# Gate-row broadcast matmuls of the fox and mLSTM heads moved to float32r with a high/low split

A Trainium2 kernel in raw Bass, reviewed for correctness before it was run.

## The reference

~~~python
import jax
import jax.numpy as jnp
from jax import lax
import numpy as np
D_MODEL = 2048
BATCH = 1
SEQ = 256
DEPTH = 2
CHUNK = 64
Q_BLOCK = 128
EPS = 1e-6
M_HEADS = 4
M_DQK = 128
M_DV = 256
F_HEADS = 8
F_DH = 128
G_HEADS = 4
G_DK = 256
G_DV = 512
G_RANK = 16
G_TAU = 16.0
D_FF = 5632
CONV_W = 3
N_EVEN = (DEPTH + 1) // 2
N_ODD = DEPTH // 2
EVEN_SIZES = (M_HEADS * M_DQK, M_HEADS * M_DQK, M_HEADS * M_DV, M_HEADS * M_DV, 2 * M_HEADS,
              F_HEADS * F_DH, F_HEADS * F_DH, F_HEADS * F_DH, F_HEADS)
EVEN_IN = sum(EVEN_SIZES)
EVEN_OUT = M_HEADS * M_DV + F_HEADS * F_DH
ODD_SIZES = (G_HEADS * G_DK, G_HEADS * G_DK, G_HEADS * G_DV, G_HEADS * G_DV, G_RANK)
ODD_IN = sum(ODD_SIZES)
ODD_OUT = G_HEADS * G_DV
kernel_name = "hybrid_mlstm_fox_gla_convffn_block"
def _split(u, sizes):
    return jnp.split(u, np.cumsum(sizes)[:-1].tolist(), axis=-1)
def rms_norm(x, w):
    xf = x.astype(jnp.float32)
    y = xf * lax.rsqrt(jnp.mean(xf * xf, axis=-1, keepdims=True) + EPS)
    return (y * w.astype(jnp.float32)).astype(x.dtype)
def _to_chunks(a):
    b, t, h = a.shape[:3]
    a = a.reshape((b, t // CHUNK, CHUNK, h) + a.shape[3:])
    return jnp.moveaxis(a, (1, 3), (0, 2))
def _from_chunks(a):
    a = jnp.moveaxis(a, (0, 2), (1, 3))
    b, nc, l, h = a.shape[:4]
    return a.reshape((b, nc * l, h) + a.shape[4:])
def mlstm(q, k, v, i_pre, f_pre):
    b, t, h, dk = q.shape
    dv = v.shape[-1]
    f32 = jnp.float32
    qc = _to_chunks(q.astype(f32) * dk ** -0.5)
    kc = _to_chunks(k.astype(f32))
    vc = _to_chunks(v.astype(f32))
    lfc = _to_chunks(jax.nn.log_sigmoid(f_pre.astype(f32)))
    igc = _to_chunks(i_pre.astype(f32))
    causal = jnp.tril(jnp.ones((CHUNK, CHUNK), dtype=bool))
    def step(carry, inp):
        c_st, n_st, m_st = carry
        qb, kb, vb, lf, ig = inp
        cum = jnp.cumsum(lf, axis=-1)
        dmat = cum[..., :, None] - cum[..., None, :] + ig[..., None, :]
        dmat = jnp.where(causal, dmat, -jnp.inf)
        inter = cum + m_st[..., None]
        m_t = jnp.maximum(inter, jnp.max(dmat, axis=-1))
        s = jnp.einsum("bhtd,bhsd->bhts", qb, kb) * jnp.exp(dmat - m_t[..., None])
        g = jnp.exp(inter - m_t)
        num = (jnp.einsum("bhts,bhsv->bhtv", s, vb)
               + g[..., None] * jnp.einsum("bhtd,bhdv->bhtv", qb, c_st))
        den = jnp.sum(s, axis=-1) + g * jnp.einsum("bhtd,bhd->bht", qb, n_st)
        h_out = num / jnp.maximum(jnp.abs(den), jnp.exp(-m_t))[..., None]
        last = cum[..., -1]
        dec = last[..., None] - cum + ig
        m_new = jnp.maximum(last + m_st, jnp.max(dec, axis=-1))
        ws = jnp.exp(dec - m_new[..., None])
        gs = jnp.exp(last + m_st - m_new)
        c_new = gs[..., None, None] * c_st + jnp.einsum("bhs,bhsd,bhsv->bhdv", ws, kb, vb)
        n_new = gs[..., None] * n_st + jnp.einsum("bhs,bhsd->bhd", ws, kb)
        return (c_new, n_new, m_new), h_out
    init = (jnp.zeros((b, h, dk, dv), f32), jnp.zeros((b, h, dk), f32), jnp.zeros((b, h), f32))
    _, hs = lax.scan(step, init, (qc, kc, vc, lfc, igc))
    return _from_chunks(hs)
def forgetting_attention(q, k, v, f_pre):
    b, t, h, d = q.shape
    cum = jnp.cumsum(jax.nn.log_sigmoid(f_pre.astype(jnp.float32)), axis=1).transpose(0, 2, 1)
    nb = t // Q_BLOCK
    q_blocks = q.reshape(b, nb, Q_BLOCK, h, d).transpose(1, 0, 2, 3, 4)
    cum_blocks = cum.reshape(b, h, nb, Q_BLOCK).transpose(2, 0, 1, 3)
    starts = jnp.arange(nb, dtype=jnp.int32) * Q_BLOCK
    key_pos = jnp.arange(t, dtype=jnp.int32)
    scale = d ** -0.5
    def one_block(args):
        qi, cum_i, start = args
        logits = jnp.einsum("bqhd,bkhd->bhqk", qi, k, preferred_element_type=jnp.float32) * scale
        logits = logits + (cum_i[..., :, None] - cum[..., None, :])
        q_pos = start + jnp.arange(Q_BLOCK, dtype=jnp.int32)
        logits = jnp.where(q_pos[:, None] >= key_pos[None, :], logits, -jnp.inf)
        p = jax.nn.softmax(logits, axis=-1)
        return jnp.einsum("bhqk,bkhd->bqhd", p.astype(v.dtype), v)
    out = lax.map(one_block, (q_blocks, cum_blocks, starts))
    return out.transpose(1, 0, 2, 3, 4).reshape(b, t, h, d)
def gla(q, k, v, log_a):
    b, t, h, dk = q.shape
    dv = v.shape[-1]
    f32 = jnp.float32
    qc = _to_chunks(q.astype(f32) * dk ** -0.5)
    kc = _to_chunks(k.astype(f32))
    vc = _to_chunks(v.astype(f32))
    lac = _to_chunks(log_a.astype(f32))
    causal = jnp.tril(jnp.ones((CHUNK, CHUNK), dtype=bool))[:, :, None]
    def step(s_st, inp):
        qb, kb, vb, la = inp
        cum = jnp.cumsum(la, axis=2)
        diff = cum[:, :, :, None, :] - cum[:, :, None, :, :]
        decay = jnp.exp(jnp.where(causal, diff, -jnp.inf))
        attn = jnp.einsum("bhtd,bhsd,bhtsd->bhts", qb, kb, decay)
        o = (jnp.einsum("bhts,bhsv->bhtv", attn, vb)
             + jnp.einsum("bhtd,bhdv->bhtv", qb * jnp.exp(cum), s_st))
        last = cum[:, :, -1:, :]
        s_new = (jnp.exp(last[:, :, 0, :])[..., None] * s_st
                 + jnp.einsum("bhsd,bhsv->bhdv", kb * jnp.exp(last - cum), vb))
        return s_new, o
    _, os_ = lax.scan(step, jnp.zeros((b, h, dk, dv), f32), (qc, kc, vc, lac))
    return _from_chunks(os_)
def even_mixer(h, w_in, m_gate_b, m_norm_w, fox_f_b, w_out):
    b, t, _ = h.shape
    u = h @ w_in
    mq, mk, mv, mo, mg, fq, fk, fv, ff = _split(u, EVEN_SIZES)
    mg = mg + m_gate_b
    hm = mlstm(mq.reshape(b, t, M_HEADS, M_DQK), mk.reshape(b, t, M_HEADS, M_DQK),
               mv.reshape(b, t, M_HEADS, M_DV), mg[..., :M_HEADS], mg[..., M_HEADS:])
    hm = rms_norm(hm.astype(h.dtype), m_norm_w.reshape(M_HEADS, M_DV))
    hm = hm * jax.nn.sigmoid(mo).reshape(b, t, M_HEADS, M_DV)
    hf = forgetting_attention(fq.reshape(b, t, F_HEADS, F_DH), fk.reshape(b, t, F_HEADS, F_DH),
                              fv.reshape(b, t, F_HEADS, F_DH), ff + fox_f_b)
    y = jnp.concatenate([hm.reshape(b, t, -1), hf.reshape(b, t, -1)], axis=-1)
    return y @ w_out
def odd_mixer(h, w_in, a_w2, a_b, g_norm_w, w_out):
    b, t, _ = h.shape
    u = h @ w_in
    gq, gk, gv, gr, ga = _split(u, ODD_SIZES)
    log_a = jax.nn.log_sigmoid((ga @ a_w2 + a_b).astype(jnp.float32)) / G_TAU
    o = gla(gq.reshape(b, t, G_HEADS, G_DK), gk.reshape(b, t, G_HEADS, G_DK),
            gv.reshape(b, t, G_HEADS, G_DV), log_a.reshape(b, t, G_HEADS, G_DK))
    o = rms_norm(o.astype(h.dtype), g_norm_w.reshape(G_HEADS, G_DV))
    o = o * jax.nn.silu(gr).reshape(b, t, G_HEADS, G_DV)
    return o.reshape(b, t, -1) @ w_out
def conv_ffn(h, w_in, conv_w, conv_b, w_out):
    u = h @ w_in
    u = lax.conv_general_dilated(u, conv_w, window_strides=(1,), padding=((CONV_W - 1, 0),),
                                 dimension_numbers=("NWC", "WIO", "NWC"),
                                 feature_group_count=2 * D_FF) + conv_b
    a, g = jnp.split(u, 2, axis=-1)
    return (a * jax.nn.gelu(g, approximate=True)) @ w_out
def setup_inputs(seed: int = 0) -> dict:
    key = jax.random.key(seed)
    ks = jax.random.split(key, 24)
    nrm = jax.random.normal
    d = D_MODEL
    x = nrm(ks[0], (BATCH, SEQ, d), jnp.float32)
    c = nrm(ks[1], (BATCH, d), jnp.float32)
    ada_w = nrm(ks[2], (DEPTH, d, 6 * d), jnp.float32) * (0.5 * d ** -0.5)
    ada_b = 0.02 * nrm(ks[3], (DEPTH, 6 * d), jnp.float32)
    norm_w = 1.0 + 0.05 * nrm(ks[4], (DEPTH, 4, d), jnp.float32)
    even_in_w = nrm(ks[5], (N_EVEN, d, EVEN_IN), jnp.float32) * d ** -0.5
    i_b = 0.1 * nrm(ks[6], (N_EVEN, M_HEADS), jnp.float32)
    f_b = jnp.linspace(3.0, 6.0, M_HEADS)[None, :] + 0.1 * nrm(ks[7], (N_EVEN, M_HEADS), jnp.float32)
    m_gate_b = jnp.concatenate([i_b, f_b], axis=-1)
    m_norm_w = 1.0 + 0.05 * nrm(ks[8], (N_EVEN, M_HEADS * M_DV), jnp.float32)
    fox_f_b = jnp.linspace(1.0, 4.0, F_HEADS)[None, :] + 0.1 * nrm(ks[9], (N_EVEN, F_HEADS), jnp.float32)
    even_out_w = nrm(ks[10], (N_EVEN, EVEN_OUT, d), jnp.float32) * EVEN_OUT ** -0.5
    odd_in_w = nrm(ks[11], (N_ODD, d, ODD_IN), jnp.float32) * d ** -0.5
    gla_a_w2 = nrm(ks[12], (N_ODD, G_RANK, G_HEADS * G_DK), jnp.float32) * G_RANK ** -0.5
    gla_a_b = 0.1 * nrm(ks[13], (N_ODD, G_HEADS * G_DK), jnp.float32)
    gla_norm_w = 1.0 + 0.05 * nrm(ks[14], (N_ODD, G_HEADS * G_DV), jnp.float32)
    odd_out_w = nrm(ks[15], (N_ODD, ODD_OUT, d), jnp.float32) * ODD_OUT ** -0.5
    ffn_in_w = nrm(ks[16], (DEPTH, d, 2 * D_FF), jnp.float32) * d ** -0.5
    ffn_conv_w = nrm(ks[17], (DEPTH, CONV_W, 1, 2 * D_FF), jnp.float32) * CONV_W ** -0.5
    ffn_conv_b = 0.02 * nrm(ks[18], (DEPTH, 2 * D_FF), jnp.float32)
    ffn_out_w = nrm(ks[19], (DEPTH, D_FF, d), jnp.float32) * D_FF ** -0.5
    return {"x": x, "c": c, "ada_w": ada_w, "ada_b": ada_b, "norm_w": norm_w,
            "even_in_w": even_in_w, "m_gate_b": m_gate_b, "m_norm_w": m_norm_w,
            "fox_f_b": fox_f_b, "even_out_w": even_out_w, "odd_in_w": odd_in_w,
            "gla_a_w2": gla_a_w2, "gla_a_b": gla_a_b, "gla_norm_w": gla_norm_w,
            "odd_out_w": odd_out_w, "ffn_in_w": ffn_in_w, "ffn_conv_w": ffn_conv_w,
            "ffn_conv_b": ffn_conv_b, "ffn_out_w": ffn_out_w}
def reference(x, c, ada_w, ada_b, norm_w, even_in_w, m_gate_b, m_norm_w, fox_f_b, even_out_w,
              odd_in_w, gla_a_w2, gla_a_b, gla_norm_w, odd_out_w, ffn_in_w, ffn_conv_w,
              ffn_conv_b, ffn_out_w):
    cond = jax.nn.silu(c)
    for layer in range(DEPTH):
        mod = (cond @ ada_w[layer] + ada_b[layer])[:, None, :]
        sh_m, sc_m, g_m, sh_f, sc_f, g_f = jnp.split(mod, 6, axis=-1)
        h = rms_norm(x, norm_w[layer, 0]) * (1.0 + sc_m) + sh_m
        j = layer // 2
        if layer % 2 == 0:
            y = even_mixer(h, even_in_w[j], m_gate_b[j], m_norm_w[j], fox_f_b[j], even_out_w[j])
        else:
            y = odd_mixer(h, odd_in_w[j], gla_a_w2[j], gla_a_b[j], gla_norm_w[j], odd_out_w[j])
        x = x + g_m * rms_norm(y, norm_w[layer, 1])
        h = rms_norm(x, norm_w[layer, 2]) * (1.0 + sc_f) + sh_f
        y = conv_ffn(h, ffn_in_w[layer], ffn_conv_w[layer], ffn_conv_b[layer], ffn_out_w[layer])
        x = x + g_f * rms_norm(y, norm_w[layer, 3])
    return x
_drawn_inputs = setup_inputs
def setup_inputs(seed=0):
    import zlib
    import numpy as np
    out = dict(_drawn_inputs(seed))
    spreads = {}
    factors = {'m_norm_w': 4.709, 'gla_a_b': 3.974, 'gla_norm_w': 3.87, 'ffn_conv_b': 3.638}
    for name, (base, spread) in spreads.items():
        noise = np.random.default_rng([zlib.crc32(name.encode()), seed]).standard_normal(out[name].shape)
        drawn = base * np.exp(spread * noise) if base else spread * noise
        out[name] = jnp.asarray(drawn.astype(out[name].dtype))
    for name, factor in factors.items():
        out[name] = (out[name] * factor).astype(out[name].dtype)
    return out
~~~

## The kernel before

This version passed the check below.

Parts that the change does not touch are left out, as marked.

~~~python
from contextlib import ExitStack
import numpy as np
import concourse.bass as bass
from concourse import mybir
F32 = mybir.dt.float32
F32R = mybir.dt.float32r
U8 = mybir.dt.uint8
ALU = mybir.AluOpType
ACT = mybir.ActivationFunctionType
AX_X = mybir.AxisListType.X
P = 128
T = 256
TB = T // P
D = 2048
DK = D // P
EPS = 1e-6
LAYERS = 2
M_HEADS, M_DQK, M_DV = 4, 128, 256
F_HEADS, F_DH = 8, 128
G_HEADS, G_DK, G_DV, G_RANK, G_TAU = 4, 256, 512, 16, 16.0
D_FF = 5632
CONV_W = 3
GATES = 16
UNIT = DK * P
RAW_SLOTS, SPLIT_SLOTS = 4, 2
PIECE = 1024
PIECES = D // P * (D // PIECE)
SECTIONS = 6 * LAYERS
ADA_SLOTS, EARLY_SLOTS = 2, 4
HEAD_SLOTS = 8
HEAD_USES = DK // RAW_SLOTS
FF_GROUPS = (16, 16, 12)
LEVELS = 8
NEG = -1e30
class Phase:
    def __init__(self, kind, layer, bodies, units, ada, group=0, dest=0, side=None, side0=0):
        self.kind, self.layer, self.bodies, self.units, self.ada = kind, layer, bodies, units, ada
        self.group, self.dest, self.side, self.side0 = group, dest, side, side0
        self.per_body = sum(ada)
# ... lines 40 to 61 left out
MQ, MK, MO, FQ, FK = 0, 4, 8, 16, 24
GQ, GK, GR = 0, 8, 16
# ... lines 64 to 95 left out
PHASES, UNITS = plan()
X_PIECES = ((0, 0, 1024), (0, 1024, 1024), (1, 0, 1024), (1, 1024, 512), (1, 1536, 512))
S_Y, S_X = 16, 24
S_R, S_RHO, S_EPS, S_WARM = 64, 66, 68, 69
CHUNKS = D // 512
PAUSE = next(ph for ph in PHASES if ph.side == "gla").a0
EARLY_END = next(ph for ph in PHASES if ph.side == "mlstm").a0
# ... lines 103 to 110 left out
V_ADAB = 0
V_NORM = V_ADAB + SECTIONS * DK
V_MNORM = V_NORM + LAYERS * 4 * DK
V_GNORM = V_MNORM + M_HEADS * M_DV // P
V_AB = V_GNORM + G_HEADS * G_DV // P
V_GATEB = V_AB + G_HEADS * G_DK // P
V_COEF = V_GATEB + 1
V_CONV = V_COEF + M_HEADS + F_HEADS
FF_TILES = 2 * D_FF // P
V_END = V_CONV + LAYERS * FF_TILES * (CONV_W + 1)
V_AT = 32 * T
REGION = V_AT + TB * D
OWN = {("ff_up", None): 8, ("columns", "fox"): 4, ("values", "fox"): 8, ("columns", "mlstm"): 14,
# ... lines 124 to 156 left out
def program(nc, w_dram, head_dram, ada_dram, c_dram, vec_dram, x_dram, ident_dram, causal_dram, blocks_dram, w2_dram, row_dram,
            out_dram):
    with ExitStack() as ctx:
        def sb(name, shape, dt=F32):
            return ctx.enter_context(nc.sbuf_tensor(name, shape, dt))
        def sem(name):
            return ctx.enter_context(nc.semaphore(name))
        def flat(ap):
            return ap.rearrange("p a t -> p (a t)")
        def split2(ap, b=TB):
            return ap.rearrange("p (b c) -> p b c", b=b)
        region_at = -(-nc.sbuf_base // 32) * 32
# ... lines 169 to 172 left out
        act = sb("act", [P, DK, 2 * T], F32R)
        raw = sb("raw", [P, RAW_SLOTS, UNIT])
        hi = sb("hi", [P, SPLIT_SLOTS, UNIT], F32R)
        lo = sb("lo", [P, SPLIT_SLOTS, UNIT], F32R)
        piece = sb("piece", [P, ADA_SLOTS, PIECE])
        cond = sb("cond", [P, D])
        part = sb("part", [P, 2 * PIECES])
        vec = sb("vec", [P, V_END])
        mod = sb("mod", [P, SECTIONS, DK])
        alpha = sb("alpha", [P, DK])
        gamma = sb("gamma", [P, DK])
        ident = sb("ident", [P, P])
        ones = sb("ones", [P, T])
        causal = sb("causal", [P, TB, T])
        blocks = sb("blocks", [P, LEVELS, P], U8)
        gates = sb("gates", [GATES, T])
        extra = sb("extra", [P, 4 * T])
        stat = sb("stat", [P, 72])
        yf = flat(y[:, :, :])
        yt = split2(yf)
        values = split2(region[:, V_AT:REGION])
        conv_a, conv_g, gelu_g, ff_m = (split2(region[:, V_AT + k * 2 * T:V_AT + (k + 1) * 2 * T], 2)
                                        for k in range(4))
        ff_sum = extra[:, 0:T]
        diag = split2(region[:, V_AT:V_AT + T])
        zeros = region[0:1, V_AT + 5 * T:V_AT + 7 * T]
        junk = region[:, V_AT + T:V_AT + 5 * T]
        gamma_rows = region[0:DK, V_AT + 7 * T:V_AT + 7 * T + P]
        gamma_row = region[:, V_AT + 8 * T:V_AT + 16 * T]
        pieces = [piece[:, 0, :], piece[:, 1, :], yf[:, 0:PIECE], yf[:, PIECE:2 * PIECE]]
        gate_t1 = region[0:GATES, MO * T:(MO + 1) * T]
        gate_t2 = region[0:GATES, (MO + 1) * T:(MO + 2) * T]
        gate_rows = extra[0:GATES, 0:T]
        def row(k):
            return extra[0:GATES, (1 + k) * T:(2 + k) * T]
        def row_twice(k):
            return extra[:, (1 + k) * T:(2 + k) * T].unsqueeze(1).broadcast_to([P, TB, T])
        def fox_part(k, a, b):
            return region[:, (MO + 4 * k + a) * T:(MO + 4 * k + b) * T]
        def fox_q(k):
            return fox_part(k, 0, 1)
        def fox_v(k):
            return split2(fox_part(k, 1, 2))
        def fox_l(k):
            return split2(fox_part(k, 2, 4))
        def m_part(k, a, b):
            return region[:, (FQ + 5 * k + a) * T:(FQ + 5 * k + b) * T]
        def m_q(k):
            return m_part(k, 0, 1)
        def m_v(k):
            return split2(m_part(k, 1, 3))
        def m_l(k):
            return split2(m_part(k, 3, 5))
# ... lines 226 to 238 left out
        bank = [ctx.enter_context(nc.psum_tensor(f"bank{k}", [P, 512], F32)) for k in range(8)]
# ... lines 240 to 274 left out
        s_hh = sem("act_hi_ready")
        s_act = sem("act_ready")
        s_row_out = sem("gamma_row_stored")
        s_row = sem("gamma_row_ready")
        s_gamma = sem("gamma_ready")
        s_gt = sem("gamma_transposed")
        s_rows = sem("gamma_rows_ready")
        s_alpha = sem("alpha_ready")
        s_x = sem("x_updated")
        s_gelu = sem("gelu_ready")
        s_mul = sem("ff_product_ready")
        s_mh = sem("mid_hi_ready")
        s_mid = sem("mid_ready")
        s_store = sem("stored")
        names = ("masks_ready", "gate_abs_exp", "gate_log_ready", "gate_rows_ready",
                 "gate_transposed", "gate_columns_ready", "fox_queries_staged", "fox_values_staged",
                 "fox_row_ready", "fox_scores_ready", "fox_inverse_ready", "fox_max_ready", "fox_exp_ready", "fox_weights_ready",
                 "fox_transposed", "fox_weights_staged", "fox_attended", "fox_stored",
                 "mlstm_queries_staged", "mlstm_values_staged", "mlstm_row_ready", "mlstm_scores_ready",
                 "mlstm_max_ready", "mlstm_exp_ready", "mlstm_weights_ready", "mlstm_transposed",
                 "mlstm_weights_staged", "mlstm_attended", "mlstm_squares_ready", "mlstm_squares_summed",
                 "mlstm_stored", "loaded_a_w2", "gla_values_staged", "gla_gate_projected",
                 "gla_gate_log_steps", "gla_decays_ready", "gla_head_staged", "gla_level_exponents",
                 "gla_level_decays", "gla_level_scaled", "gla_level_product", "gla_level_used",
                 "gla_attended", "gla_squares_ready", "gla_squares_summed", "gla_mean_ready",
                 "gla_root_ready", "gla_rstd_ready", "gla_stored", "output_gate_ready", "gated",
                 "gated_hi_ready", "gated_lo_ready")
        s = {k: sem(k) for k in names}
        block = ctx.enter_context(nc.Block())
        def unit(ph, i, j):
            return ph.n0 + i * ph.units + j
# ... lines 306 to 308 left out
        def _(sp):
            sp.dma_start(cond[:, :], c_dram.broadcast_to([P, D])).then_inc(s_in["c"], 16)
            sp.dma_start(x[:, :, :], x_dram).then_inc(s_in["x"], 16)
            sp.dma_start(ident[:, :], ident_dram).then_inc(s_in["ident"], 16)
# ... lines 313 to 318 left out
            for kt in range(DK):
# ... lines 320 to 325 left out
                if kt == 0:
                    sp.dma_start(vec[:, :], vec_dram).then_inc(s_in["vec"], 16)
                if kt >= RAW_SLOTS:
                    sp.wait_ge(s_slab, kt - RAW_SLOTS + 1)
# ... lines 330 to 332 left out
            sp.dma_start(causal[:, :, :], causal_dram).then_inc(s_in["causal"], 16)
            sp.dma_start(extra[:, :], blocks_dram).then_inc(s_in["blocks"], 16)
            for n in range(RAW_SLOTS):
                sp.wait_ge(s_slab, DK - RAW_SLOTS + n + 1)
# ... lines 337 to 380 left out
        def _(sc):
# ... lines 382 to 448 left out
            def gamma_row_dmas(ph, j):
# ... lines 450 to 453 left out
                if j == 5:
                    if ph.kind == "mixed":
                        sc.wait_ge(*((s["mlstm_stored"], 2 + M_HEADS) if ph.layer == 0 else (s["gla_stored"], G_HEADS)))
                    sc.wait_ge(s_row_out, 16 * (m + 1))
                    sc.dma_start(gamma_row, row_dram.broadcast_to([P, D])).then_inc(s_row, 16)
            def gate_ln():
                sc.wait_ge(s_evac, 2 + 1)
# ... lines 461 to 469 left out
            def before_split(ph, i, j):
                if ph.side == "fox":
                    pair, r = fox_pair(ph, i, j)
                    if r == 0:
                        sc.wait_ge(s_hea, 4)
                        sc.wait_ge(s["gate_columns_ready"], 1)
                        for k in range(2):
                            sc.activation(fox_q(k), u_tile(FQ + 2 * pair + k), ACT.Copy,
                                          scale=float(F_DH) ** -0.5).then_inc(s["fox_queries_staged"], 1)
                if ph.side == "mlstm" and j == 0:
                    sc.wait_ge(s["fox_stored"], 2 + F_HEADS)
# ... lines 481 to 616 left out
            def gate_work(ph, j):
# ... lines 618 to 627 left out
                if ph.layer == 1 and j == 4:
                    gated_to_act(ph, 3)
            def head():
                sc.wait_ge(s_in["c"], 16)
                sc.activation(cond[:, :], cond[:, :], ACT.Silu).then_inc(s_cond, 1)
                square_x(0)
                for b in range(0, 8, 2):
                    sc.wait_ge(s_xt, b + 1)
                    sc.activation(y[:, 2 * b:2 * b + 2, :], split2(bank[b][:, :]), ACT.Copy).then_inc(s_xta, 1)
                for kt in range(DK):
                    b = kt // 2
# ... lines 639 to 688 left out
                                sc.activation(stat[:, S_WARM:S_WARM + 1], stat[:, S_EPS:S_EPS + 1], ACT.Sqrt)
                            if j > 0 and ph.token_unit(j - 1)[3]:
                                square_y(ph, ph.tiles * i + ph.token_unit(j - 1)[0])
                            elif j == 0 and i > 0:
                                square_y(ph, ph.tiles * i - 1)
                if ph.kind == "ff_up" and ph.group > 0:
                    sc.wait_ge(s_unit, SPLIT_SLOTS + ph.n0)
                repeat(sc, ph, body)
                last_up = ph
                if ph.sums:
                    square_y(ph, CHUNKS - 1)
                    token_root(S_R, TB)
        @block.gpsimd
        def _(gp):
            gp.memset(ones[:, :], 1.0).then_inc(s_ones, 1)
            gp.memset(zeros, 0.0).then_inc(s_zeros, 1)
            gp.sem_inc(s_mul, 2)
            for ph in PHASES:
                if ph is PHASES[0]:
                    gp.wait_ge(s_in["blocks"], 16)
                    gp.tensor_copy(blocks[:, :, :].rearrange("p l t -> p (l t)"), extra[:, :])\
                      .then_inc(s["masks_ready"], 1)
                    gp.wait_ge(s["masks_ready"], 1)
                    gp.memset(extra[:, T:3 * T], 0.0).then_inc(s["masks_ready"], 1)
                if ph.kind == "values" and ph.layer == 0 and ph.side is None:
                    gp.wait_ge(s_evac, 2 + ph.t0 + ph.tiles)
                    gp.wait_ge(s["gate_columns_ready"], 1)
                    with gp.Fori(0, F_HEADS // 2) as i:
                        gp.wait_ge(s["fox_attended"], 2 * (i + 1))
                        for k in range(2):
                            gp.tensor_copy(fox_v(k), values[:, :, bass.ds(M_HEADS * M_DV + 2 * P * i + P * k, P)])\
                              .then_inc(s["fox_values_staged"], 1)
                if ph.side == "mlstm":
                    gp.wait_ge(s_evac, 2 + ph.t0)
                    gp.wait_ge(s["fox_stored"], 2 + F_HEADS)
                    with gp.Fori(0, M_HEADS // 2) as i:
                        gp.wait_ge(s["mlstm_squares_summed"], 2 * (i + 1))
                        for k in range(2):
                            gp.tensor_copy(m_v(k), values[:, :, bass.ds(512 * i + 256 * k, 256)])\
                              .then_inc(s["mlstm_values_staged"], 1)
                if ph.side == "gla" and ph.side0 == 0:
                    def stage_values(h, ph=ph):
                        gp.wait_ge(s_evac, 2 + ph.t0 + h + 1)
                        if not first_body(h):
                            gp.wait_ge(s["gla_squares_summed"], h)
                        gp.tensor_copy(g_v, values[:, :, bass.ds(h * G_DV, G_DV)]).then_inc(s["gla_values_staged"], 1)
                    stage_values(0)
                    with gp.Fori(1, G_HEADS) as h:
                        stage_values(h)
                if ph.kind == "ff_up" and ph.layer == 0:
                    def body(i, ph=ph):
                        for slot in range(2):
                            p = ph.pairs + 2 * i + slot + 1
                            at_ = bass.ds(2 * i + slot, 1)
                            gp.wait_ge(s_gelu, p)
                            gp.tensor_tensor(ff_m[:, slot, :], conv_a[:, slot, :], gelu_g[:, slot, :],
                                             ALU.mult).then_inc(s_mul, 1)
                            gp.wait_ge(s_mh, p)
                            gp.tensor_tensor(flat(mid[:, at_, T:2 * T]), ff_m[:, slot, :],
                                             flat(mid[:, at_, 0:T].bitcast(F32)), ALU.subtract).then_inc(s_mid, 1)
                    repeat(gp, ph, body)
        @block.vector
        def _(ve):
# ... lines 752 to 755 left out
            def split(n, slot, raw_slot):
                ve.wait_ge(s_hi, n + 1)
                ve.tensor_tensor(lo[:, slot, :], raw[:, raw_slot, :], hi[:, slot, :].bitcast(F32),
                                 ALU.subtract).then_inc(s_lo, 1)
            def split_next(ph, i, j):
                m = ph.n0 + j + 1
# ... lines 762 to 777 left out
            def mean(dst, src, width):
                ve.tensor_scalar(dst, src, 1.0 / width, EPS, ALU.mult, ALU.add).then_inc(s_mean, 1)
            def rooted(dst):
                ve.wait_ge(s_root, roots.step())
                ve.reciprocal(dst, dst).then_inc(s_v, own.tick())
                mine()
            def norm_weight(layer, part):
# ... lines 785 to 787 left out
                ve.scalar_tensor_tensor(out=alpha[:, :], in0=mod[:, scl, :], scalar=1.0, in1=vec[:, w:w + DK],
                                        op0=ALU.add, op1=ALU.mult).then_inc(s_alpha, 1)
            def x_sum(q, tb):
                ve.wait_ge(s_xsq, len(X_PIECES) * q + (2, 5)[tb])
                ve.tensor_reduce(stat[:, S_RHO + tb:S_RHO + tb + 1], stat[:, S_X + 3 * tb:S_X + 3 * tb + 3], AX_X,
                                 ALU.add).then_inc(s_mean, 1)
            def x_diag(q, tb):
                rho = stat[:, S_RHO + tb:S_RHO + tb + 1]
                rooted(rho)
                ve.tensor_scalar(diag[:, tb, :], ident[:, :], rho, None, ALU.mult).then_inc(s_diag, 1)
            def pre_norm(ph):
                q = 2 * ph.layer + int(ph.kind == "ff_up")
# ... lines 800 to 806 left out
                def low(p):
                    ve.wait_ge(s_hh, 8 * (q - 1) + p + 1)
                    ve.tensor_tensor(act[:, 2 * p:2 * p + 2, T:2 * T], y[:, 2 * p:2 * p + 2, :],
                                     act[:, 2 * p:2 * p + 2, 0:T].bitcast(F32), ALU.subtract).then_inc(s_act, 1)
                ve.wait_ge(s_alpha, q)
                for p in (1, 3):
# ... lines 813 to 821 left out
            def gate_weight(layer, part):
                w = V_NORM + (4 * layer + 2 * part + 1) * DK
                ve.wait_ge(s_mod, 6 * layer + 3 * part + 3)
                ve.tensor_tensor(gamma[:, :], mod[:, 6 * layer + 3 * part + 2, :], vec[:, w:w + DK],
                                 ALU.mult).then_inc(s_gamma, 1)
            def gamma_to_rows(ph):
                m = 2 * ph.layer + int(ph.kind == "ff_down")
                ve.wait_ge(s_gt, m + 1)
                ve.tensor_copy(gamma_rows, bank[4][0:DK, 0:P]).then_inc(s_rows, 1)
            def by_gamma(ph, chunk, first=0, last=TB):
# ... lines 832 to 836 left out
                ve.tensor_tensor(yt[:, first:last, at], yt[:, first:last, at],
                                 gamma_row[:, at].unsqueeze(1).broadcast_to([P, last - first, 512]),
                                 ALU.mult).then_inc(s_yg, 1)
            def post_norm(ph, between):
                last = ph is PHASES[-1]
# ... lines 842 to 844 left out
                ve.wait_ge(s_ysq, TB * CHUNKS * (m + 1))
                ve.tensor_reduce(r, split2(stat[:, S_Y:S_Y + TB * CHUNKS]), AX_X, ALU.add).then_inc(s_mean, 1)
                by_gamma(ph, CHUNKS - 1, 1, 2)
                between()
                rooted(r)
                ve.wait_ge(s_yg, (CHUNKS + 1) * (m + 1))
                for k, (tb, at, size) in enumerate(X_PIECES):
# ... lines 852 to 854 left out
                    ve.scalar_tensor_tensor(out=x_at, in0=yt[:, tb, at:at + size], scalar=r[:, tb:tb + 1], in1=x_at,
                                            op0=ALU.mult, op1=ALU.add).then_inc(s_x, 1)
                if not last:
                    x_diag(m + 1, 0)
                    x_sum(m + 1, 1)
                    x_diag(m + 1, 1)
            def ff_product(ph, q, slot):
                ve.wait_ge(s_gelu, ph.pairs + q + 1)
                if not isinstance(q, int) or ph.pairs + q >= 2:
                    ve.wait_ge(s_mid, ph.pairs + q - 1)
                ve.tensor_tensor(ff_m[:, slot, :], conv_a[:, slot, :], gelu_g[:, slot, :], ALU.mult).then_inc(s_mul, 1)
            def mid_low(ph, q, slot):
                ve.wait_ge(s_mh, ph.pairs + q + 1)
                at_ = bass.ds(q, 1)
                ve.tensor_tensor(flat(mid[:, at_, T:2 * T]), ff_m[:, slot, :], flat(mid[:, at_, 0:T].bitcast(F32)),
                                 ALU.subtract).then_inc(s_mid, 1)
            def gate_rows_ready():
                ve.wait_ge(s["gate_log_ready"], 1)
                ve.scalar_tensor_tensor(out=gate_t2, in0=gates[:, :], scalar=0.0, in1=gate_t1, op0=ALU.min,
                                        op1=ALU.subtract).then_inc(s_v, own.tick())
                mine()
                ve.wait_ge(s["masks_ready"], 2)
                ve.tensor_tensor_scan(gate_rows, ones[0:GATES, :], gate_t2, 0.0, ALU.mult, ALU.add)\
                  .then_inc(s_v, own.tick())
                mine()
                ve.tensor_copy(gate_rows[0:M_HEADS, :], gates[0:M_HEADS, :]).then_inc(s["gate_rows_ready"], 1)
            def row_of(k, head):
                ve.wait_ge(s["gate_rows_ready"], 1)
                return ve.tensor_scalar(row(k), gate_rows, vec[0:GATES, bass.ds(V_COEF + head, 1)], None, ALU.mult)
            def before_split(ph, i, j):
                if ph.side == "fox":
                    pair, r = fox_pair(ph, i, j)
                    if r == 0:
                        for k in range(2):
                            row_of(k, M_HEADS + 2 * pair + k).then_inc(s["fox_row_ready"], 1)
                    if r == 2:
                        for k in range(2):
                            ve.wait_ge(s["fox_exp_ready"], 2 * pair + k + 1)
                            inverted(4 * k + 2).then_inc(s["fox_inverse_ready"], 1)
                if ph.side == "mlstm" and j == 0:
                    for k in range(2):
                        row_of(k, 2 * i + k).then_inc(s["mlstm_row_ready"], 1)
                if ph.side == "gla":
                    h = ph.side0 + i
# ... lines 899 to 917 left out
            def masked_max(l_, bank_, at_):
                ve.tensor_tensor(l_, split2(bank_[:, :]), causal[:, :, :], ALU.add).then_inc(s_v, own.tick())
                mine()
                ve.tensor_reduce(stat[:, at_:at_ + 2], l_, AX_X, ALU.max).then_inc(s_v, own.tick())
# ... lines 922 to 1023 left out
            def after_evac(ph, i, j):
# ... lines 1025 to 1037 left out
                if ph.side == "decay" and j == 3:
                    ve.wait_ge(s["gla_gate_log_steps"], 3 * i + 3)
                    ve.scalar_tensor_tensor(out=g_decay(i), in0=g_decay(i), scalar=0.0, in1=g_abs, op0=ALU.min,
                                            op1=ALU.subtract).then_inc(s["gla_decays_ready"], 1)
            def gate(ph, c):
                gate0 = tail(ph)[2]
                ve.wait_ge(s["output_gate_ready"], 2 * ph.layer + c + 1)
                four = y[:, 4 * c:4 * c + 4, :]
                ve.tensor_tensor(four, four, split2(region[:, (gate0 + 4 * c) * T:(gate0 + 4 * c + 4) * T], 4),
                                 ALU.mult).then_inc(s["gated"], 1)
            def low_part(ph, c):
                k = tail(ph)[0].index(c)
# ... lines 1050 to 1097 left out
            def head_modulation(kt):
# ... lines 1099 to 1106 left out
                ve.scalar_tensor_tensor(out=alpha[:, kt:kt + 1], in0=mod[:, 1, kt:kt + 1], scalar=1.0,
                                        in1=vec[:, V_NORM + kt:V_NORM + kt + 1], op0=ALU.add,
                                        op1=ALU.mult).then_inc(s_hmod, 1)
            def head_low(kt):
                ve.wait_ge(s_hhi, kt + 1)
                ve.tensor_tensor(act[:, kt, T:2 * T], y[:, kt, :], act[:, kt, 0:T].bitcast(F32),
                                 ALU.subtract).then_inc(s_hact, 1)
            def head():
                ve.wait_ge(s_in["ident"], 16)
                for tb in range(TB):
# ... lines 1117 to 1119 left out
                for kt in range(DK):
# ... lines 1121 to 1126 left out
                    if kt == 0:
                        ve.wait_ge(s_in["vec"], 16)
                    head_modulation(kt)
                    if kt == 0:
                        for b in range(1, 8, 2):
                            ve.wait_ge(s_xt, b + 1)
                            ve.tensor_copy(y[:, 2 * b:2 * b + 2, :], split2(bank[b][:, :])).then_inc(s_xtv, 1)
                    else:
                        head_low(kt - 1)
# ... lines 1136 to 1142 left out
            for ph in PHASES:
# ... lines 1144 to 1148 left out
                if ph.side == "fox" and ph.side0 == 0:
                    ve.wait_ge(s["gate_transposed"], 1)
                    ve.tensor_copy(stat[:, 32:32 + TB * GATES], bank[7][:, 0:TB * GATES])\
                      .then_inc(s["gate_columns_ready"], 1)
                if ph.kind == "mixed":
                    gate_tail(ph)
# ... lines 1155 to 1157 left out
                def body(i, ph=ph, late_gamma=late_gamma):
# ... lines 1159 to 1168 left out
                    for j in range(ph.units):
# ... lines 1170 to 1214 left out
                        elif ph.kind == "gates":
                            bias = vec[0:GATES, V_GATEB:V_GATEB + 1] if ph.layer == 0 else 0.0
                            ve.tensor_scalar(gates[:, :], tile_ps[0:GATES], bias, None, ALU.add).then_inc(s_evac, 1)
                        elif ph.kind == "columns" and ph.layer == 0:
                            ve.tensor_copy(region[:, bass.ds((ph.dest + ph.units * i + j) * T, T)], tile_ps)\
# ... lines 1220 to 1223 left out
                        elif ph.kind == "ff_up":
# ... lines 1225 to 1236 left out
                            ve.tensor_scalar(out_, tile_sum, vec[:, bass.ds(ch + 2, 1)], vec[:, bass.ds(ch + 3, 1)],
                                             ALU.mult, ALU.add).then_inc(s_v, own.tick())
                            mine()
                            ve.scalar_tensor_tensor(out=out_[:, 1:T], in0=tile_sum[:, 0:T - 1],
                                                    scalar=vec[:, bass.ds(ch + 1, 1)], in1=out_[:, 1:T],
                                                    op0=ALU.mult, op1=ALU.add).then_inc(s_v, own.tick())
                            mine()
                            ve.scalar_tensor_tensor(out=out_[:, 2:T], in0=tile_sum[:, 0:T - 2],
                                                    scalar=vec[:, bass.ds(ch, 1)], in1=out_[:, 2:T],
                                                    op0=ALU.mult, op1=ALU.add).then_inc(s_evac, 1)
                        after_evac(ph, i, j)
                        for more in range(1, ph.ada[j]):
# ... lines 1249 to 1274 left out
        def _(pe):
            def x_block(to, kt, tb):
                at = (kt % 2) * T + tb * P
                return pe.matmul(to[:, at:at + P], x[:, tb, kt * P:(kt + 1) * P], diag[:, tb, :], start=True, stop=True)
            def head():
                for tb in range(TB):
                    pe.wait_ge(s_diag, tb + 1)
# ... lines 1282 to 1320 left out
                        i_ = x_block(bank[4 + p % 4], kt, tb)
                i_.then_inc(s_tp, 1)
            def transposes(dst, src):
                for tb, sb_ in ((0, 0), (1, 0), (1, 1)):
                    i_ = pe.transpose(dst[:, sb_ * T + tb * P:sb_ * T + (tb + 1) * P],
                                      src[:, tb, sb_ * P:(sb_ + 1) * P], ident[:, :])
                return i_
            def fox_work(ph, i, j):
                pair, r = fox_pair(ph, i, j)
                for k in range(2):
                    done = 2 * pair + k + 1
                    if r == 0:
                        pe.wait_ge(s["fox_stored"], 2 * (pair + 1))
                        pe.wait_ge(s["fox_queries_staged"], done)
                        pe.wait_ge(s["fox_row_ready"], done)
                        pe.matmul(split2(bank[4 + k][:, :]), ones[:, 0:P], row_twice(k), start=True, stop=False)
                        for tb in range(TB):
                            seen = (tb + 1) * P
                            i_ = pe.matmul(bank[4 + k][:, tb * T:tb * T + seen], fox_q(k)[:, tb * P:(tb + 1) * P],
                                           region[:, bass.ds((FK + k + 2 * pair) * T, seen)], start=False,
                                           stop=tb == TB - 1)
                        i_.then_inc(s["fox_scores_ready"], 1)
                    if r == 2:
                        pe.wait_ge(s["fox_weights_ready"], done)
                        transposes(bank[4 + k], fox_l(k)).then_inc(s["fox_transposed"], 1)
                    if r == 3:
                        pe.wait_ge(s["fox_values_staged"], done)
                        pe.wait_ge(s["fox_weights_staged"], done)
                        pe.matmul(bank[4 + k][:, 0:T], fox_v(k)[:, 0, :], fox_l(k)[:, 0, :], start=True, stop=False)
                        pe.matmul(bank[4 + k][:, P:T], fox_v(k)[:, 1, :], fox_l(k)[:, 1, P:T], start=False, stop=True)\
                          .then_inc(s["fox_attended"], 1)
            def mlstm_work(ph, i, j):
                for k in range(2):
                    done = 2 * i + k + 1
                    if j == 0:
                        pe.wait_ge(s["mlstm_stored"], 2 * (i + 1))
                        pe.wait_ge(s["mlstm_queries_staged"], done)
                        pe.wait_ge(s["mlstm_row_ready"], done)
                        pe.matmul(split2(bank[4 + 2 * k][:, :]), ones[:, 0:P], row_twice(k), start=True, stop=True)
                        for tb in range(TB):
                            i_ = pe.matmul(bank[5 + 2 * k][:, tb * T:(tb + 1) * T], m_q(k)[:, tb * P:(tb + 1) * P],
                                           region[:, bass.ds((MK + k) * T + i * 2 * T, T)], start=True, stop=True)
                        i_.then_inc(s["mlstm_scores_ready"], 1)
                    if j == 1:
                        pe.wait_ge(s["mlstm_weights_ready"], done)
                        transposes(bank[4 + 2 * k], m_l(k)).then_inc(s["mlstm_transposed"], 1)
                    if j == 2:
                        pe.wait_ge(s["mlstm_values_staged"], done)
                        pe.wait_ge(s["mlstm_weights_staged"], done)
                        for dv in range(2):
                            dst = bank[5 + 2 * k][:, dv * T:(dv + 1) * T]
                            pe.matmul(dst, m_v(k)[:, 0, dv * P:(dv + 1) * P], m_l(k)[:, 0, :], start=True, stop=False)
                            i_ = pe.matmul(dst[:, P:T], m_v(k)[:, 1, dv * P:(dv + 1) * P], m_l(k)[:, 1, P:T],
                                           start=False, stop=True)
# ... lines 1375 to 1412 left out
            def gla_work(ph, i, j):
# ... lines 1414 to 1418 left out
                else:
# ... lines 1420 to 1423 left out
                    for dv in range(4):
                        dst = bank[6 + dv // 2][:, (dv % 2) * T:(dv % 2 + 1) * T]
                        pe.matmul(dst, g_v[:, 0, dv * P:(dv + 1) * P], g_s[:, 0, :], start=True, stop=False)
                        i_ = pe.matmul(dst[:, P:T], g_v[:, 1, dv * P:(dv + 1) * P], g_s[:, 1, 0:P], start=False,
                                       stop=True)
                    i_.then_inc(s["gla_attended"], 1)
            def gla_sums(heads):
                pe.wait_ge(s["gla_squares_ready"], heads)
                if not (isinstance(heads, int) and heads == G_HEADS):
                    pe.wait_ge(s["gla_level_used"], heads * (LEVELS + 1) + 1)
                for dv in range(4):
                    i_ = pe.matmul(bank[5][:, T:2 * T], ones[:, 0:P], g_sq[:, dv, :], start=dv == 0, stop=dv == 3)
                i_.then_inc(s["gla_squares_summed"], 1)
            pe.sem_inc(s_unit, SPLIT_SLOTS)
            pe.sem_inc(s["fox_attended"], 2)
            pe.sem_inc(s["mlstm_squares_summed"], 2)
            pe.wait_ge(s_ones, 1)
            pe.wait_ge(s_in["ident"], 16)
            head()
            for ph in PHASES:
                if ph is PHASES[1]:
                    pe.wait_ge(s_hea, 4)
                    pe.wait_ge(s_hev, 4)
                if ph.norms:
                    q = 2 * ph.layer + int(ph.kind == "ff_up")
                    keep_busy(q)
                    x_first_transposes(q)
                    for p in (4, 5):
                        x_transposes(q, p)
                if ph.side == "fox" and ph.side0 == 0:
                    pe.wait_ge(s["gate_rows_ready"], 1)
                    for tb in range(TB):
                        i_ = pe.transpose(bank[7][:, tb * GATES:(tb + 1) * GATES], gate_rows[:, tb * P:(tb + 1) * P],
                                          ident[0:GATES, 0:GATES])
                    i_.then_inc(s["gate_transposed"], 1)
                def columns(ph, i, j, slot):
                    pe.wait_ge(s_evac, ph.t0 + i * ph.tiles + j + 1)
# ... lines 1461 to 1525 left out
def kernel(x, c, ada_w, ada_b, norm_w, even_in_w, m_gate_b, m_norm_w, fox_f_b, even_out_w, odd_in_w, gla_a_w2,
# ... lines 1527 to 1577 left out
    conv = np.concatenate([ffn_conv_w.reshape(LAYERS, CONV_W, 2, D_FF // P, P),
                           ffn_conv_b.reshape(LAYERS, 1, 2, D_FF // P, P)], axis=1)
    conv = conv.transpose(4, 0, 3, 2, 1).reshape(P, -1)
    vec = np.zeros((P, V_END), np.float32)
    vec[:, V_ADAB:V_NORM] = per_channel(ada_b)
    vec[:, V_NORM:V_MNORM] = per_channel(norm_w)
    vec[:, V_MNORM:V_GNORM] = per_channel(m_norm_w)
    vec[:, V_GNORM:V_AB] = per_channel(gla_norm_w)
    vec[:, V_AB:V_GATEB] = per_channel(gla_a_b)
    vec[0:GATES, V_GATEB] = np.concatenate([m_gate_b[0], fox_f_b[0]])
    for h in range(M_HEADS):
        vec[h, V_COEF + h] = 1.0
        vec[M_HEADS + h, V_COEF + h] = -1.0
    for h in range(F_HEADS):
        vec[2 * M_HEADS + h, V_COEF + M_HEADS + h] = -1.0
    vec[:, V_CONV:V_END] = conv
    tok = np.arange(T)
    causal = np.zeros((P, TB, T), np.float32)
    for tb in range(TB):
        causal[:, tb][tok[None, :] > (tok[tb * P:(tb + 1) * P])[:, None]] = NEG
    blocks = np.zeros((P, LEVELS, P), np.float32)
    a, b = np.arange(P)[:, None], np.arange(P)[None, :]
    blocks[:, 0][a == b] = 1
    for lv in range(1, LEVELS):
        size = 1 << (lv - 1)
        blocks[:, lv][(a // size % 2 == 0) & (b // size == a // size + 1)] = 1
    arrays = {
        "w_units": units,
        "head_units": np.ascontiguousarray(even[:, 3080:5128].reshape(DK, P, D)),
        "ada_pieces": np.ascontiguousarray(ada),
        "c_row": np.ascontiguousarray(c),
# ... lines 1609 to 1616 left out
    aps = [nc.dram_tensor(k, v.shape, mybir.dt.from_np(v.dtype), kind="ExternalInput").ap()
           for k, v in arrays.items()]
    row = nc.dram_tensor("gamma_scratch", (1, D), F32, kind="Internal").ap()
    out = nc.dram_tensor("x_out", (P, TB, D), F32, kind="ExternalOutput").ap()
# ... lines 1621 to 1624 left out
~~~

## The change

The matmul that broadcasts a head's gate row over all 128 partitions now takes float32r operands in place of fp32 ones. To keep fp32 accuracy, the gate rows are split once into a rounded high part on partitions 0–15 and a remainder on partitions 32–47. The same ±1 coefficients sit on both partition groups, so one contraction adds the two parts back together. The float32r rows reuse the bytes of the old row buffers inside `extra`, and a float32r copy of the ones matrix serves as the stationary operand.

~~~diff
--- before.py
+++ after.py
@@ -20,8 +20,9 @@
 G_HEADS, G_DK, G_DV, G_RANK, G_TAU = 4, 256, 512, 16, 16.0
 D_FF = 5632
 CONV_W = 3
 GATES = 16
+LOW = 32
 UNIT = DK * P
 RAW_SLOTS, SPLIT_SLOTS = 4, 2
 PIECE = 1024
 PIECES = D // P * (D // PIECE)
@@ -185,9 +186,12 @@
         ones = sb("ones", [P, T])
         causal = sb("causal", [P, TB, T])
         blocks = sb("blocks", [P, LEVELS, P], U8)
         gates = sb("gates", [GATES, T])
+        extra_at = -(-nc.sbuf_base // 32) * 32
         extra = sb("extra", [P, 4 * T])
+        rows = nc.alloc_sbuf_tensor_at("rows", [P, 2, T], F32R, offset=extra_at + 4 * T)
+        ones_r = sb("ones_r", [P, P], F32R)
         stat = sb("stat", [P, 72])
         yf = flat(y[:, :, :])
         yt = split2(yf)
         values = split2(region[:, V_AT:REGION])
@@ -202,12 +206,11 @@
         pieces = [piece[:, 0, :], piece[:, 1, :], yf[:, 0:PIECE], yf[:, PIECE:2 * PIECE]]
         gate_t1 = region[0:GATES, MO * T:(MO + 1) * T]
         gate_t2 = region[0:GATES, (MO + 1) * T:(MO + 2) * T]
         gate_rows = extra[0:GATES, 0:T]
-        def row(k):
-            return extra[0:GATES, (1 + k) * T:(2 + k) * T]
+        gate_parts = extra[0:LOW + GATES, 3 * T:4 * T]
         def row_twice(k):
-            return extra[:, (1 + k) * T:(2 + k) * T].unsqueeze(1).broadcast_to([P, TB, T])
+            return rows[:, k, :].unsqueeze(1).broadcast_to([P, TB, T])
         def fox_part(k, a, b):
             return region[:, (MO + 4 * k + a) * T:(MO + 4 * k + b) * T]
         def fox_q(k):
             return fox_part(k, 0, 1)
@@ -286,9 +289,9 @@
         s_mh = sem("mid_hi_ready")
         s_mid = sem("mid_ready")
         s_store = sem("stored")
         names = ("masks_ready", "gate_abs_exp", "gate_log_ready", "gate_rows_ready",
-                 "gate_transposed", "gate_columns_ready", "fox_queries_staged", "fox_values_staged",
+                 "gate_high_ready", "gate_parts_ready", "gate_transposed", "gate_columns_ready", "fox_queries_staged", "fox_values_staged",
                  "fox_row_ready", "fox_scores_ready", "fox_inverse_ready", "fox_max_ready", "fox_exp_ready", "fox_weights_ready",
                  "fox_transposed", "fox_weights_staged", "fox_attended", "fox_stored",
                  "mlstm_queries_staged", "mlstm_values_staged", "mlstm_row_ready", "mlstm_scores_ready",
                  "mlstm_max_ready", "mlstm_exp_ready", "mlstm_weights_ready", "mlstm_transposed",
@@ -700,17 +703,19 @@
                     token_root(S_R, TB)
         @block.gpsimd
         def _(gp):
             gp.memset(ones[:, :], 1.0).then_inc(s_ones, 1)
+            gp.wait_ge(s_ones, 1)
+            gp.tensor_copy(ones_r[:, :], ones[:, 0:P]).then_inc(s_ones, 1)
             gp.memset(zeros, 0.0).then_inc(s_zeros, 1)
             gp.sem_inc(s_mul, 2)
             for ph in PHASES:
                 if ph is PHASES[0]:
                     gp.wait_ge(s_in["blocks"], 16)
                     gp.tensor_copy(blocks[:, :, :].rearrange("p l t -> p (l t)"), extra[:, :])\
                       .then_inc(s["masks_ready"], 1)
                     gp.wait_ge(s["masks_ready"], 1)
-                    gp.memset(extra[:, T:3 * T], 0.0).then_inc(s["masks_ready"], 1)
+                    gp.memset(extra[:, T:4 * T], 0.0).then_inc(s["masks_ready"], 1)
                 if ph.kind == "values" and ph.layer == 0 and ph.side is None:
                     gp.wait_ge(s_evac, 2 + ph.t0 + ph.tiles)
                     gp.wait_ge(s["gate_columns_ready"], 1)
                     with gp.Fori(0, F_HEADS // 2) as i:
@@ -877,11 +882,18 @@
                 ve.tensor_tensor_scan(gate_rows, ones[0:GATES, :], gate_t2, 0.0, ALU.mult, ALU.add)\
                   .then_inc(s_v, own.tick())
                 mine()
                 ve.tensor_copy(gate_rows[0:M_HEADS, :], gates[0:M_HEADS, :]).then_inc(s["gate_rows_ready"], 1)
+                ve.wait_ge(s["gate_rows_ready"], 1)
+                ve.tensor_copy(rows[0:GATES, 0, :], gate_rows).then_inc(s["gate_high_ready"], 1)
+                ve.wait_ge(s["gate_high_ready"], 1)
+                ve.tensor_copy(gate_parts[0:GATES, :], rows[0:GATES, 0, :].bitcast(F32))
+                ve.tensor_tensor(gate_parts[LOW:LOW + GATES, :], gate_rows, rows[0:GATES, 0, :].bitcast(F32),
+                                 ALU.subtract).then_inc(s["gate_parts_ready"], 1)
             def row_of(k, head):
-                ve.wait_ge(s["gate_rows_ready"], 1)
-                return ve.tensor_scalar(row(k), gate_rows, vec[0:GATES, bass.ds(V_COEF + head, 1)], None, ALU.mult)
+                ve.wait_ge(s["gate_parts_ready"], 1)
+                return ve.tensor_scalar(rows[0:LOW + GATES, k, :], gate_parts,
+                                        vec[0:LOW + GATES, bass.ds(V_COEF + head, 1)], None, ALU.mult)
             def before_split(ph, i, j):
                 if ph.side == "fox":
                     pair, r = fox_pair(ph, i, j)
                     if r == 0:
@@ -1332,9 +1344,9 @@
                     if r == 0:
                         pe.wait_ge(s["fox_stored"], 2 * (pair + 1))
                         pe.wait_ge(s["fox_queries_staged"], done)
                         pe.wait_ge(s["fox_row_ready"], done)
-                        pe.matmul(split2(bank[4 + k][:, :]), ones[:, 0:P], row_twice(k), start=True, stop=False)
+                        pe.matmul(split2(bank[4 + k][:, :]), ones_r[:, :], row_twice(k), start=True, stop=False)
                         for tb in range(TB):
                             seen = (tb + 1) * P
                             i_ = pe.matmul(bank[4 + k][:, tb * T:tb * T + seen], fox_q(k)[:, tb * P:(tb + 1) * P],
                                            region[:, bass.ds((FK + k + 2 * pair) * T, seen)], start=False,
@@ -1355,9 +1367,9 @@
                     if j == 0:
                         pe.wait_ge(s["mlstm_stored"], 2 * (i + 1))
                         pe.wait_ge(s["mlstm_queries_staged"], done)
                         pe.wait_ge(s["mlstm_row_ready"], done)
-                        pe.matmul(split2(bank[4 + 2 * k][:, :]), ones[:, 0:P], row_twice(k), start=True, stop=True)
+                        pe.matmul(split2(bank[4 + 2 * k][:, :]), ones_r[:, :], row_twice(k), start=True, stop=True)
                         for tb in range(TB):
                             i_ = pe.matmul(bank[5 + 2 * k][:, tb * T:(tb + 1) * T], m_q(k)[:, tb * P:(tb + 1) * P],
                                            region[:, bass.ds((MK + k) * T + i * 2 * T, T)], start=True, stop=True)
                         i_.then_inc(s["mlstm_scores_ready"], 1)
@@ -1436,9 +1448,9 @@
                 i_.then_inc(s["gla_squares_summed"], 1)
             pe.sem_inc(s_unit, SPLIT_SLOTS)
             pe.sem_inc(s["fox_attended"], 2)
             pe.sem_inc(s["mlstm_squares_summed"], 2)
-            pe.wait_ge(s_ones, 1)
+            pe.wait_ge(s_ones, 2)
             pe.wait_ge(s_in["ident"], 16)
             head()
             for ph in PHASES:
                 if ph is PHASES[1]:
@@ -1589,8 +1601,9 @@
         vec[h, V_COEF + h] = 1.0
         vec[M_HEADS + h, V_COEF + h] = -1.0
     for h in range(F_HEADS):
         vec[2 * M_HEADS + h, V_COEF + M_HEADS + h] = -1.0
+    vec[LOW:LOW + GATES, V_COEF:V_CONV] = vec[0:GATES, V_COEF:V_CONV]
     vec[:, V_CONV:V_END] = conv
     tok = np.arange(T)
     causal = np.zeros((P, TB, T), np.float32)
     for tb in range(TB):
~~~

## The check

The check is the build for the chip, then a run in the instruction-level simulator with its race detector on. The run must end, and the outputs must be finite and agree with the reference within bounds. The ways it can end:

A. it passes
B. a data race: two accesses to the same memory (SBUF, PSUM or DRAM) that nothing orders, a PSUM bank conflict among them
C. a semaphore race: a wait that different increments can meet, or an increment or clear that is not ordered with a wait and can change what the wait sees
D. deadlock or hang: instructions wait on each other for ever, whether the build finds the cycle, the simulator stops, or the run times out
E. NaN or inf turns up in an output or on the way
F. wrong values: finite, but they differ from the reference by more than the check allows
G. a read of memory that was never written or still holds another tile's data, or an access out of bounds
H. the build refuses the kernel: no space, an operand or instruction that the hardware rules do not allow, or a check of the builder such as low-precision accumulation
I. the chip stops the program with an error

## The review, before the run

**Aliased buffer.** `rows` sits at `extra_at + 4 * T`, which is 1024 bytes into `extra` and so at column T. It is 2·256·4 = 2048 bytes long and covers `extra[:, T:3T]`, exactly the old `row(0)` and `row(1)`. `gate_parts` is `extra[0:48, 3T:4T]`, and `gate_rows` stays in `0:T`. The three do not overlap. `extra_at` uses the same round-up as `region_at`. The sizes from `vec` on (4276 bytes, padded to 4288, then multiples of 32) leave the base aligned at that point.

**Initialisation.** The matmul reads all 128 partitions of `rows[:, k, :]`. Partitions 48–127 come from `gp.memset(extra[:, T:4 * T], 0.0)`. Partitions 16–31 are zeros from `gate_parts` times zeros from `vec`. The memset was widened to 4T, so the gap in `gate_parts` is written. The memset follows the mask copy through `masks_ready` 1. Vector waits for `masks_ready` 2 before the scan, hence before any write to `rows`. PE gets the order through `fox_row_ready` and `mlstm_row_ready`.

**Vector chain.** The gate copy increments `gate_rows_ready`, and Vector waits on it before reading `gate_rows`. The write of `rows[0:16, 0]` is followed by a wait on `gate_high_ready`. The next two instructions write disjoint halves of `gate_parts`, and only the second carries `gate_parts_ready`.

This is the least trusted place. The copy into `gate_parts[0:GATES, :]` has no increment of its own. VectorE is a strict FIFO and the later `tensor_tensor` signals at completion, so the wait in `row_of` covers both. PE code here relies on the same rule when it puts one increment on the last matmul of a group. `row_of` then overwrites `rows[0:16, 0]`, and its temporary readers have finished by that point.

**Reuse over trips.** `row_of` overwrites bytes that PE read for the previous pair. Vector consumed that pair's scores in between, as it did with the old rows at the same addresses. `gate_parts` is read only by Vector. Any later user of `extra` that was safe after the row matmuls is also safe after the `row_of` calls that precede them. The omitted code could use `extra[:, 3T:4T]` during layer 0, but nothing shown does.

**Semaphores.** `s_ones` gets one increment from the memset. GpSimd waits for it, and then the copy increments to 2, so the increments are ordered. PE waits for 2. The two new semaphores receive one increment each, and each wait is for 1. No new cycle appears, because GpSimd waits only on its own memset.

**Hardware rules.** The `tensor_tensor` inputs both start at partition 0, and its output starts at 32, a quadrant boundary. The 48-partition accesses start at 0. Both matmul operands are float32r, and every direct write to `rows` and `ones_r` has float32r output. The exception is the zeros on partitions 48–127, written through the fp32 alias; a strict producer check by address could object. `mid` looks like a precedent for a float32r tensor over `region`.

**Space.** The large buffers come to 192 KiB. The small ones come to about 15.1 KiB and `ones_r` adds 512 bytes, about 212,576 bytes in all. The Trainium skill's SBUF page gives about 208 KiB usable, which is 212,992 bytes. About 400 bytes remain for the initial base, so it is tight but fits.

**Numerics.** The high part times ±1 is exact. The remainder is exact in fp32 and is then rounded once more to float32r. The sum is near fp32 accuracy, which suits exponents of cumulative log gates. `vec[LOW:LOW + GATES, V_COEF:V_CONV]` is copied after both coefficient loops. In fox, the float32r `start=True` matmul opens the bank and the fp32 matmuls accumulate onto it, with the same flags as before.

Chances: A 0.85, B 0.04, C 0.01, D 0.01, E 0.01, F 0.03, G 0.01, H 0.04, I 0.00.

Forecast: A

## The result

The version read memory that it had not written, or went out of bounds.

~~~text
RuntimeError: Attempt to read data for sbuf tensor rows_50 (id: 27) accessed memory that's potentially conflicting with
  - extra (line 162, 
~~~

## The repair

A later version passed the same check. Against the failing version:

~~~diff
--- before.py
+++ after.py
@@ -708,19 +708,20 @@
             gp.tensor_copy(ones_r[:, :], ones[:, 0:P]).then_inc(s_ones, 1)
             gp.memset(zeros, 0.0).then_inc(s_zeros, 1)
             gp.sem_inc(s_mul, 2)
             for ph in PHASES:
                 if ph is PHASES[0]:
                     gp.wait_ge(s_in["blocks"], 16)
                     gp.tensor_copy(blocks[:, :, :].rearrange("p l t -> p (l t)"), extra[:, :])\
                       .then_inc(s["masks_ready"], 1)
                     gp.wait_ge(s["masks_ready"], 1)
-                    gp.memset(extra[:, T:4 * T], 0.0).then_inc(s["masks_ready"], 1)
+                    gp.memset(rows[:, :, :].bitcast(F32), 0.0)
+                    gp.memset(extra[:, 3 * T:4 * T], 0.0).then_inc(s["masks_ready"], 1)
                 if ph.kind == "values" and ph.layer == 0 and ph.side is None:
                     gp.wait_ge(s_evac, 2 + ph.t0 + ph.tiles)
                     gp.wait_ge(s["gate_columns_ready"], 1)
                     with gp.Fori(0, F_HEADS // 2) as i:
                         gp.wait_ge(s["fox_attended"], 2 * (i + 1))
                         for k in range(2):
                             gp.tensor_copy(fox_v(k), values[:, :, bass.ds(M_HEADS * M_DV + 2 * P * i + P * k, P)])\
                               .then_inc(s["fox_values_staged"], 1)
                 if ph.side == "mlstm":
~~~

## Why

The fault is that one group of bytes is written under one tensor name and read under another. `rows` is placed by `nc.alloc_sbuf_tensor_at("rows", [P, 2, T], F32R, offset=extra_at + 4 * T)`. The offset is 4·256 = 1024 bytes, so `rows` covers the same 2048 bytes per partition as `extra[:, T:3 * T]`.

The order of events for those bytes is as follows.

1. SP loads the block masks into all of `extra` with `sp.dma_start(extra[:, :], blocks_dram)`.
2. GpSimd copies the masks out, then clears with `gp.memset(extra[:, T:4 * T], 0.0)`. On all 128 partitions the bytes of `rows` were now last written as `extra`.
3. Vector writes through `rows`, but only on its low partitions. `ve.tensor_copy(rows[0:GATES, 0, :], gate_rows)` covers 0–15, and `row_of` writes `rows[0:LOW + GATES, k, :]`, which is 0–47.
4. PE reads `row_twice(k)`, which is `rows[:, k, :]` on all 128 partitions, as the moving operand against `ones_r[:, :]`.

In step 4 partitions 48–127 of each row, 80 partitions of 1024 bytes, had never been written as `rows`. They hold zeros that belong to `extra`. The simulator refuses a read of bytes that still belong to another tensor, and the message names exactly this pair: a read for `rows_50` conflicting with `extra`.

Before the change, `row(k)` and `row_twice(k)` were both slices of `extra`. The same zeros were then cleared and read under one name.

In the repair, the line that removes the fault is `gp.memset(rows[:, :, :].bitcast(F32), 0.0)`. It writes the same zeros to the same bytes on all 128 partitions, but through `rows`, so the later reads find `rows` as the last writer. The narrowed `gp.memset(extra[:, 3 * T:4 * T], 0.0)` no longer claims those bytes. It still clears the `gate_parts` columns, which are written and read as `extra`. The clearing of `gate_parts` has nothing to do with the message.

The repair leaves the placement of `rows` over `extra` untouched, and that version passed. Overlap alone is therefore not refused; the name under which the bytes were last written is what counts.

The repair changes no value in those bytes. The `masks_ready` count of 2 that Vector waits for is also unchanged, with the increment still on the last memset. It satisfies the ownership check and does not correct an arithmetic or ordering fault in the lines shown.

The message is cut off and does not name the reading instruction. Vector's earlier reads of `rows[0:GATES, 0, :]` touch only bytes just written through `rows`. If ownership is kept byte by byte, the first offending read is therefore the broadcast matmul. Which head's matmul came first, fox or mLSTM, is not shown by the message. A contraction over partitions 0–47 only would also avoid the unowned bytes; that is not run.

## On a chip

By the code shown, this refusal is the checker's: the memset puts zeros into the same addresses, and `masks_ready` followed by the row semaphores orders that write before the matmul. The SBUF keeps no tensor names in anything shown here, and no chip run of this version is shown.

## The review in hindsight

The review found the exact bytes. It wrote "Partitions 48–127 come from `gp.memset(extra[:, T:4 * T], 0.0)`" and treated this as closing the question of initialisation. It assumed that zeros at the right address count as written for `rows`, without asking there under which name they were written and read.

It came close again with "written through the fp32 alias; a strict producer check by address could object", but placed this among the float32r points of its hardware rules and gave G only 0.01. The appeal to `mid` as a precedent is not borne out for this read by the printed lines. There the low half of `mid` is written through `mid` itself, and the high half is read through `mid`; the writer of the high half is not printed, and none of those lines shows a read of `mid` over bytes last written as `region`.

The comparison that shows the fault before a run is short. `row_of` writes `rows[0:LOW + GATES, k, :]`, `row_twice` reads `rows[:, k, :]`, and the remaining 80 partitions have only `extra` as writer. The byte arithmetic and the semaphore order in the review were right.

## What to carry to other kernels

When a change gives a second tensor name to bytes of an existing buffer, list for every read through either name the partitions and columns it covers, and check that each was last written through that same name. Pay special attention to zero padding, because the clearing memset can stay on the old name, as here, while the compute writes only the active partitions. The simulator here accepted the overlapping placement itself and refused only the read across names.
